# A change to a kernel

A Trainium2 kernel in raw Bass. Each change is traced through the code before it is run; then its result is given, and at the end why.

## The inputs

From the reference program:

~~~python
D_MODEL = 1024
BATCH = 1
SEQ = 512
DEPTH = 2
CHUNK = 64
N_HEADS = 8
HEAD_DIM = 64
ATTN_W = N_HEADS * HEAD_DIM
KV_DIM = HEAD_DIM
IDX_HEADS = 4
IDX_DIM = 64
TOPK_MAX = 256
Q_BLOCK = 128
SSM_W = D_MODEL - ATTN_W
SSM_GROUP = 16
SSM_GROUPS = SSM_W // SSM_GROUP
SSM_STATE = 64
SCAN_BLOCK = 128
DT_MIN = 1e-3
DT_MAX = 1e-1
ROPE_THETA = 500000.0
ROT_DIM = HEAD_DIM // 4
D_FF = 2816
MIX_W = ATTN_W + SSM_W
EPS = 1e-6
N_MOD = 9
IN_COLS = ATTN_W + 2 * KV_DIM + IDX_HEADS * IDX_DIM + IDX_DIM + IDX_HEADS + SSM_W
IN_SPLITS = (
    ATTN_W,
    ATTN_W + KV_DIM,
    ATTN_W + 2 * KV_DIM,
    ATTN_W + 2 * KV_DIM + IDX_HEADS * IDX_DIM,
    ATTN_W + 2 * KV_DIM + IDX_HEADS * IDX_DIM + IDX_DIM,
    ATTN_W + 2 * KV_DIM + IDX_HEADS * IDX_DIM + IDX_DIM + IDX_HEADS,
)
kernel_name = 'hybrid_dsa_s5_macaron_adaln'
~~~

The reference program's inputs, by name, type and shape:

~~~text
x: float32 [1, 512, 1024]
c: float32 [1, 1024]
positions: int32 [1, 512]
mod_w: float32 [2, 1024, 9216]
mod_b: float32 [2, 9216]
norm_g: float32 [2, 3, 1024]
ffn1_w1: float32 [2, 1024, 2816]
ffn1_w3: float32 [2, 1024, 2816]
ffn1_w2: float32 [2, 2816, 1024]
ffn2_w1: float32 [2, 1024, 2816]
ffn2_w3: float32 [2, 1024, 2816]
ffn2_w2: float32 [2, 2816, 1024]
w_in: float32 [2, 1024, 1476]
w_out: float32 [2, 1024, 1024]
attn_gain: float32 [2, 512]
ssm_gain: float32 [2, 512]
ssm_a_re: float32 [2, 32, 64]
ssm_a_im: float32 [2, 32, 64]
ssm_log_dt: float32 [2, 32]
ssm_b_re: float32 [2, 32, 64, 16]
ssm_b_im: float32 [2, 32, 64, 16]
ssm_c_re: float32 [2, 32, 16, 64]
ssm_c_im: float32 [2, 32, 16, 64]
ssm_d: float32 [2, 32, 16]
glu_w: float32 [2, 512, 512]
glu_b: float32 [2, 512]
final_g: float32 [1024]
~~~

## The kernel

This version passes the check below. Parts that the changes do not touch are left out, as marked.

~~~python
from contextlib import ExitStack
import numpy as np
import concourse.bass as bass
from concourse import mybir
F32 = mybir.dt.float32
F32R = mybir.dt.float32r
I32 = mybir.dt.int32
ALU = mybir.AluOpType
ACT = mybir.ActivationFunctionType
ds = bass.ds
P = 128
DEPTH = 2
D = 1024
KT = D // P
SEQ = 512
QB = SEQ // P
F = 2816
FT = F // P
# ... lines 19 to 23 left out
SW = 512
ST = SW // P
# ... lines 26 to 31 left out
N_MOD = 9
# ... lines 33 to 44 left out
ROUND = 12582912.0
HALF_PI = 1.5707963267948966
# ... lines 47 to 54 stand in the diff
LAYER_CHUNKS = 2 * FFN_CHUNKS + MIX_CHUNKS
assert LAYER_CHUNKS % RING == 0
# ... lines 57 to 59 left out
MOD_FIRST, MOD_PER = (3, 2), (3, 2)
MOD_BASE, MOD_COUNT = (0, 6 * KT), (6 * KT, 3 * KT)
MOD_CHUNKS = [[[MOD_BASE[e] + i for i in range(MOD_PER[e] * (f - MOD_FIRST[e]), MOD_PER[e] * (f - MOD_FIRST[e] + 1))
                if 0 <= i < MOD_COUNT[e]] for f in range(FT)] for e in range(2)]
MOD_SUM = ({}, {})
for e in range(2):
    for f in range(FT):
# ... lines 67 to 76 stand in the diff
def shape_constants():
    t = np.zeros((P, C_COLS + 4), np.float32)
# ... lines 79 to 95 left out
class Signal:
    def __init__(self, sem, per, start=0):
        self.sem, self.per, self.start = sem, per, start
    def after(self, layer, k):
        return layer * self.per + (self.start + k + 1)
    def at(self, layer, k):
        return self.sem, self.after(layer, k)
class Chain:
    def __init__(self, eng, sem, layer, per):
        self.eng, self.sem, self.base, self.n = eng, sem, layer * per, 0
# ... lines 106 to 110 left out
def trunk(nc, a):
    ctx = ExitStack()
    with ctx:
        def sb(name, shape, dt=F32, at=None):
            return (at or ctx).enter_context(nc.sbuf_tensor(name, shape, dt))
        def sem(name):
            return ctx.enter_context(nc.semaphore(name))
# ... lines 118 to 120 left out
        stage = sb("stage", [P, RING, 1024])
        w_hi = sb("w_hi", [P, RING, 1024], F32R)
        w_lo = sb("w_lo", [P, RING, 1024], F32R)
        mod_stage = sb("mod_stage", [P, MOD_RING, D])
        mod_acc = sb("mod_acc", [P, D])
        tmp_a = sb("tmp_a", [P, 2, SEQ])
        tmp_b = sb("tmp_b", [P, 2, SEQ])
# ... lines 128 to 132 left out
        modb = sb("modb", [P, DEPTH * N_MOD * KT])
        modc = sb("modc", [P, N_MOD, KT])
# ... lines 135 to 149 stand in the diff
        mag_l = sb("mag_l", [P, NQ])
        quads = s5_t[:, 10:12, :].rearrange("p t q -> p (t q)")
# ... lines 152 to 179 stand in the diff
        u_hi, u_lo = (h_hi, h_hi, v_hi), (h_lo, h_lo, v_lo)
        MIX = ExitStack()
        q_t = sb("q_t", [P, AT, SEQ], at=MIX)
# ... lines 183 to 221 left out
        ps = ctx.enter_context(nc.psum_tensor("ps", [P, 8, 512], F32))
        in_shift = [sem(f"in_shift{i}") for i in range(KT)]
        in_scale = [sem(f"in_scale{i}") for i in range(KT)]
        in_x = [sem(f"in_x{b}") for b in range(QB)]
        in_pos, in_vec, in_const, in_c, in_v, in_sel, in_cols = (sem(n) for n in (
# ... lines 227 to 230 left out
        w_split_hi = Signal(sem("w_split_hi"), LAYER_CHUNKS)
        w_split_lo = Signal(sem("w_split_lo"), LAYER_CHUNKS, RING)
        w_used = Signal(sem("w_used"), LAYER_CHUNKS, RING)
# ... lines 234 to 243 stand in the diff
        silu_c = sem("silu_c")
        credits = sem("credits")
        ms_ready = Signal(sem("ms_ready"), 4)
        rstd_ready = Signal(sem("rstd_ready"), 4)
        bcast = Signal(sem("bcast"), 4)
# ... lines 249 to 252 left out
        r_done = Signal(sem("r_done"), 3)
        t_ready = Signal(sem("t_ready"), 3 * KT)
        bias_done = Signal(sem("bias_done"), 3)
        sh_ready = Signal(sem("sh_ready"), 3)
# ... lines 257 to 270 stand in the diff
        z_copy = Signal(sem("z_copy"), 12)
# ... lines 272 to 339 left out
        w2 = [a["ffn1_w2"], a["ffn2_w2"]]
        def tiles(w, layer, k0, k, col, width=P):
            v = w.rearrange("l (k p) n -> l p k n", p=P)
            return v[ds(layer, 1), :, k0:k0 + k, ds(col, width)].rearrange("a p k n -> (a p) k n")
        def settle(eng):
# ... lines 345 to 353 stand in the diff
            total = sum(loads(e) for e in range(c % RING, LAYER_CHUNKS, RING))
            upto = sum(loads(e) for e in range(c % RING, c + 1, RING))
# ... lines 356 to 368 stand in the diff
        def z_bank(t):
# ... lines 370 to 374 left out
        def _(sp):
            def load_w(layer, c, src):
# ... lines 377 to 384 left out
            def load_mod(layer, q):
                src_layer, part = mod_of(layer, q // KT)
                sp.wait_ge(*m_used.at(layer, q - MOD_RING))
                src = a["mod_w"].rearrange("l k n -> (l k) n")[
                    ds(src_layer * D + (q % KT) * P, P), ds(part * D, D)]
                sp.dma_start(mod_stage[:, q % MOD_RING, :], src).then_inc(m_loaded[q % MOD_RING], 16)
            def load_up(layer, ffn, f, c):
                load_w(layer, c, tiles(w1[ffn], layer, 0, KT, f * P))
                load_w(layer, c + 1, tiles(w3[ffn], layer, 0, KT, f * P))
# ... lines 394 to 407 left out
            def following(layer, ffn, m):
                if ffn == 0:
                    return mix_src(layer, m)
                return tiles((w1[0], w3[0])[m], (layer + 1) % DEPTH, 0, KT, 0)
            sp.dma_start(c_row[:], a["c"].rearrange("o (k p) -> (o k) p", p=P)).then_inc(in_c, 16)
            sp.dma_start(ident[:], a["consts"][:, C_ID:C_ID + P]).then_inc(in_const, 16)
# ... lines 414 to 433 stand in the diff
                        for g2 in range(2):
                            v = a["ssm_log_dt"][ds(l, 1)].rearrange("o (m t i) -> t o m i", t=2, i=GI)[g2]
                            sp.dma_start(s5_ldt[g2 * NS:(g2 + 1) * NS, :].rearrange("p (m i) -> p m i", i=GI),
                                         v.rearrange("o m i -> (o m) i").partition_broadcast(NS)).then_inc(s5_in.sem, 16)
# ... lines 438 to 463 stand in the diff
                            v = a[name][ds(l, 1)].rearrange("o (m t i) c p -> o (i c) m t p", t=2, i=GI)
                            v = v.rearrange("o q m t p -> (o q) m t p")
                            for g2 in range(2):
                                sp.dma_start(c_raw[:, i, :, g2 * NS:(g2 + 1) * NS], v[:, :, g2, :]).then_inc(mix_in.sem, 16)
# ... lines 468 to 480 left out
            for b in range(QB):
                sp.wait_ge(out_copy_d, b + 1)
                sp.dma_start(a["out"].rearrange("o (b p) d -> (o b) p d", p=P)[b, :, SW:D], o_n[:, b, 1, :]).then_inc(out_dma[1], 16)
            sp.wait_ge(out_dma[1], 16 * QB)
        @block.scalar
        def _(act):
            def split_hi(layer, c):
                n = chunk_size(c)
                act.wait_ge(w_loaded[c % RING], slot_loaded(layer, c))
                used(act, layer, c - RING)
# ... lines 491 to 497 stand in the diff
                nc.scalar.activation(dst, x[:, n, :], ACT.Square).then_inc(sq_done.sem, 1)
            def scaled_hi(layer, k3, n):
                if n == 0:
                    act.wait_ge(*a_ready.at(layer, k3))
                nc.scalar.activation(u_hi[k3][:, n, :], x[:, n, :], ACT.Copy, scale=a_col[:, n:n + 1]).then_inc(u_hi_done.sem, 1)
            def norm_hi(layer, k3, shift_part, c, r_sb, ring, row):
                act.wait_ge(*bcast.at(layer, (0, 1, 3)[k3]))
                nc.scalar.activation(r_sb, ps[:, 7, :], ACT.Copy).then_inc(r_done.sem, 1)
                for k in range(KT):
# ... lines 507 to 509 left out
                    nc.scalar.activation(h_hi[:, k, :], ring[:, k % 4, :], ACT.Identity,
                                         bias=modc[:, shift_part, k:k + 1]).then_inc(h_hi_done.sem, 1)
                    if k == 5:
                        used(act, layer, c)
                        nc.scalar.activation(row, ps[0:2, ROW_BANK[k3], 0:2 * P], ACT.Copy).then_inc(row_done.sem, 1)
# ... lines 515 to 519 left out
            act.dma_start(vraw[64:72, 0, :], a["ssm_gain"].rearrange("l (k p) -> (l k) p", p=P)).then_inc(in_v, 16)
# ... lines 521 to 528 stand in the diff
            for n in range(KT):
                scaled_hi(0, 0, n)
            def rope_sines():
                act.wait_ge(rope_angle, 1)
                nc.scalar.activation(rope_s[:], rope_a[:, 0, :], ACT.Sin).then_inc(rope_sin, 1)
                nc.scalar.activation(rope_c[:], rope_a[:, 1, :], ACT.Sin).then_inc(rope_sin, 1)
            def s5_parameters(l):
                act.wait_ge(*s5_sel.at(l, 0))
                nc.scalar.activation(s5_a[:].rearrange("p t q -> p (t q)"), ps[:, 6, 16:16 + 2 * NQ], ACT.Copy).then_inc(s5_act.sem, 1)
                act.wait_ge(s5_in.sem, 64 * l + 64)
                nc.scalar.activation(s5_t[:, 0, :], s5_ldt[:], ACT.Exp).then_inc(s5_act.sem, 1)
            def s5_exp_sin(l):
                act.wait_ge(*s5_vec.at(l, 0))
                nc.scalar.activation(s5_t[:, 3, :], s5_t[:, 1, :], ACT.Exp).then_inc(s5_act.sem, 1)
                nc.scalar.activation(mag_l[:], s5_t[:, 1, :], ACT.Exp, scale=float(L)).then_inc(s5_act.sem, 1)
                act.wait_ge(*s5_vec.at(l, 1))
                nc.scalar.activation(s5_t[:, 6:8, :].rearrange("p t q -> p (t q)"),
# ... lines 546 to 577 stand in the diff
                    if t < 2:
                        act.wait_ge(*first_scaled.at(l, 1 + t))
                        nc.scalar.activation(z_t[:, t, :], z_t[:, t, :], ACT.Identity, bias=bias_col[:, t:t + 1]).then_inc(z_copy.sem, 1)
# ... lines 581 to 718 left out
                for n in range(ST):
# ... lines 720 to 722 left out
                    nc.scalar.activation(tmp_a[:, n % 2, :], ps[:, n, :], ACT.Tanh, scale=0.5,
                                         bias=half_bias[:, n:n + 1]).then_inc(glu_act.sem, 1)
# ... lines 725 to 731 left out
                for n in range(ST):
                    act.wait_ge(*ssm_f.at(l, n))
                    nc.scalar.activation(h_hi[:, AT + n, :], tmp_a[:, n % 2, :], ACT.Copy).then_inc(ssm_hi.sem, 1)
                for n in range(KT):
                    split_hi(l, m0 + 16 + n + AHEAD)
                    squares(l, KT + n)
                    scaled_hi(l, 2, n)
            for l in range(DEPTH):
# ... lines 740 to 746 stand in the diff
            act.wait_ge(*rstd_ready.at(DEPTH, 0))
            for b in range(QB):
                nc.scalar.activation(o_n[:, b, 0, :], ps[:, out_bank(b, 0), :], ACT.Copy, scale=rstd[:, b:b + 1]).then_inc(out_copy, 1)
# ... lines 750 to 753 left out
        def _(dve):
            V = nc.vector
            def split_lo(layer, c):
                n = chunk_size(c)
                dve.wait_ge(*w_split_hi.at(layer, c))
                V.tensor_tensor(w_lo[:, c % RING, 0:n], stage[:, c % RING, 0:n],
                                w_hi[:, c % RING, 0:n].bitcast(F32), ALU.subtract).then_inc(w_split_lo.sem, 1)
            def partition_sums(layer, j, acc, bank):
# ... lines 762 to 767 left out
            def mod_chunk(layer, q):
                s, k = q % MOD_RING, q % KT
                chunk = mod_stage[:, s, :]
# ... lines 771 to 774 left out
                else:
                    i = V.scalar_tensor_tensor(out=mod_acc[:], in0=chunk, scalar=c_silu[:, k:k + 1],
                                               in1=mod_acc[:], op0=ALU.mult, op1=ALU.add)
                i.then_inc(m_used.sem, 1)
                if k == KT - 1:
# ... lines 780 to 786 stand in the diff
                    i = V.tensor_tensor(modc[q, part, :], ps[q, 7, r:D // QUAD:P // QUAD],
                                        modb[q, ds(bias_layer * (N_MOD * KT) + part * KT, KT)], ALU.add)
                i.then_inc(mod_done.sem, 1)
            def rms(layer, idx, width, step):
                V.tensor_scalar(ms[:], ps[:, 6, 0:QB], 1.0 / width, EPS, ALU.mult, ALU.add).then_inc(ms_ready.sem, 1)
            def norm_scale(layer, k3, step):
                scale_part, shift_part = ((1, 0), (4, 3), (7, 6))[k3]
                dve.wait_ge(*mod_done.at(layer, scale_part - 2))
                step(V.tensor_copy(sh2[:, :, 0], modc[:, shift_part, :]))
                V.tensor_tensor(sh2[:, :, 1], modc[:, shift_part, :], sh2[:, :, 0].bitcast(F32), ALU.subtract).then_inc(sh_ready.sem, 1)
            def norm_column(layer, k3):
                V.scalar_tensor_tensor(out=a_col[:], in0=modc[:, (1, 4, 7)[k3], :], scalar=1.0,
                                       in1=vcols[:, ds(layer * (3 * KT) + k3 * KT, KT)],
                                       op0=ALU.add, op1=ALU.mult).then_inc(a_ready.sem, 1)
                dve.wait_ge(*a_ready.at(layer, k3))
            def scaled_lo(layer, k3, n):
                dve.wait_ge(*u_hi_done.at(layer, k3 * KT + n))
                V.scalar_tensor_tensor(out=u_lo[k3][:, n, :], in0=x[:, n, :], scalar=a_col[:, n:n + 1],
                                       in1=u_hi[k3][:, n, :].bitcast(F32), op0=ALU.mult, op1=ALU.subtract).then_inc(u_done.sem, 1)
# ... lines 806 to 808 left out
            def norm(layer, k3, c, r_sb, ring):
                shift = modc[:, (0, 3, 6)[k3], :]
                dve.wait_ge(*r_done.at(layer, k3))
                for k in range(KT + 1):
# ... lines 813 to 818 left out
                    if k >= 1:
                        e = k3 * KT + k - 1
                        dve.wait_ge(*h_hi_done.at(layer, e))
# ... lines 822 to 828 stand in the diff
                if n == 0:
                    return
                e = k // KT * (KT - 2) + n - 1
                dve.wait_ge(*sq_done.at(layer, k))
                if n > 1:
                    dve.wait_ge(*sq_sum.at(layer, e - 1))
                V.tensor_tensor(tmp_a[:, 0, :], tmp_a[:, 0, :], tmp_b[:, n % 2, :], ALU.add).then_inc(sq_sum.sem, 1)
# ... lines 836 to 844 stand in the diff
                step(V.tensor_scalar(n, z, INV_2PI, ROUND, ALU.mult, ALU.add))
                step(V.tensor_scalar(n, n, ROUND, None, ALU.subtract))
                step(V.scalar_tensor_tensor(out=r, in0=n, scalar=-TWO_PI_A, in1=z, op0=ALU.mult, op1=ALU.add))
# ... lines 848 to 854 left out
            first = Chain(dve, credits, 0, 0)
            first(V.memset(ones, 1.0), V.memset(mhalf, -0.5))
            V.memset(ms[:, 0:1], 0.0).then_inc(w_split_lo.sem, RING)
            V.memset(ms[:, 1:2], 0.0).then_inc(w_used.sem, RING)
            V.memset(ms[:, 2:3], 0.0).then_inc(m_used.sem, MOD_RING)
            V.memset(ms[:, 3:4], 0.0).then_inc(g_full.sem, 2)
# ... lines 861 to 871 stand in the diff
            def first_shift(k):
                dve.wait_ge(in_shift[k], 16)
                if k == 0:
                    dve.wait_ge(silu_c, 1)
                    first(V.tensor_scalar(mod_acc[:], mod_first[:, 0, k, :], c_silu[:, k:k + 1], None, ALU.mult))
# ... lines 877 to 895 stand in the diff
            def rope_angles():
# ... lines 897 to 904 left out
            def rope_tables():
                dve.wait_ge(rope_sin, 2)
                first(V.tensor_scalar(rope_s[:], rope_s[:], cols[:, 1:2], None, ALU.mult),
                      V.tensor_scalar(rope_c[:], rope_c[:], cols[:, 2:3], cols[:, 3:4], ALU.mult, ALU.add))
# ... lines 909 to 945 left out
            def s5_factor(l, step):
# ... lines 947 to 956 left out
            def ffn_dve(l, ffn):
                c0, f0 = FFN_BASE[ffn], ffn * FT
# ... lines 959 to 1008 stand in the diff
            def mixer_dve(l, step):
                m0 = MIX_BASE
# ... lines 1011 to 1185 left out
                for n in range(ST):
# ... lines 1187 to 1191 left out
                    V.tensor_tensor(h_lo[:, AT + n, :], tmp_a[:, n % 2, :], h_hi[:, AT + n, :].bitcast(F32), ALU.subtract).then_inc(mix_done.sem, 1)
                norm_scale(l, 2, step)
                norm_column(l, 2)
                for n in range(KT):
# ... lines 1196 to 1202 stand in the diff
            for l in range(DEPTH):
                steps[0] = 0
# ... lines 1205 to 1227 left out
        def _(pool):
# ... lines 1229 to 1257 left out
            def s5_rot(l, m, step):
# ... lines 1259 to 1263 left out
                for k in range(6):
                    n = 1 << k
                    e = [en[:, z, k, m * GI:(m + 1) * GI].unsqueeze(2).broadcast_to((P, GI, n)) for z in range(2)]
                    cmul(step, [r[z][:, :, n:2 * n] for z in range(2)], [r[z][:, :, 0:n] for z in range(2)], e,
# ... lines 1268 to 1278 stand in the diff
                pool.wait_ge(*bb_done.at(l, 0))
                def att_power(b):
                    pool.wait_ge(*att_ms.at(l, b))
                    Q.tensor_tensor(att_ss[:, 2:3], att_ss[:, 1:2], mhalf[:, 0:1], ALU.pow).then_inc(att_rs.sem, 1)
# ... lines 1283 to 1295 left out
        def _(pe):
            mm = nc.tensor.matmul
            def split3(out, w, rhs_hi, rhs_lo, first, last):
                hi, lo = w
                mm(out, hi, rhs_hi, start=first, stop=False)
                mm(out, hi, rhs_lo, start=False, stop=False)
                return mm(out, lo, rhs_hi, start=False, stop=last)
            def w_tile(c, k):
                s = slice(k * P, (k + 1) * P)
                return w_hi[:, c % RING, s], w_lo[:, c % RING, s]
            def chunk_ready(layer, c):
                pe.wait_ge(*w_split_lo.at(layer, c))
            def mod_sum(layer, j):
                pe.wait_ge(*acc_ready.at(layer, j))
                pe.wait_ge(*mod_done.at(layer, j - 1))
                mm(ps[:, 7, 0:D // QUAD], sel[:], quads, start=True, stop=True).then_inc(mod_psum.sem, 1)
# ... lines 1312 to 1326 left out
            def first_pair(layer, k3, idx, c):
# ... lines 1328 to 1331 left out
                for k in range(KT):
# ... lines 1333 to 1341 left out
                        rms_bcast(layer, idx)
# ... lines 1343 to 1349 stand in the diff
                    for k in range(KT):
                        i = shift_row(k3, c, k)
                i.then_inc(w_used.sem, 1)
# ... lines 1353 to 1372 left out
            for n in range(KT):
# ... lines 1374 to 1379 left out
                i.then_inc(first_x, 1)
            pe.wait_ge(silu_c, 1)
            pe.wait_ge(in_v, 16 * 5)
            nc.tensor.transpose(ps[:, 6, 0:80], vraw[0:80, 0, :], ident[0:80, 0:80]).then_inc(prologue, 1)
# ... lines 1384 to 1427 stand in the diff
                    if f == 1:
# ... lines 1429 to 1435 left out
            def s5_select(l):
# ... lines 1437 to 1443 left out
            def mixer_pe(l):
                m0 = MIX_BASE
# ... lines 1446 to 1618 left out
                for n in range(ST):
# ... lines 1620 to 1625 left out
                    i.then_inc(w_used.sem, 1)
# ... lines 1627 to 1631 left out
                for n in range(KT):
# ... lines 1633 to 1639 stand in the diff
                            i = split3(ps[:, 4 + n % 2, :], w_tile(c, k), h_hi[:, k, :], h_lo[:, k, :], k == 0, k == KT - 1)
                        i.then_inc(w_used.sem, 1)
# ... lines 1642 to 1666 left out
~~~

## The check

Each version is built for the chip and then run in the instruction-level simulator with its race detector on. The run must end, and the outputs must be finite and agree with the reference within bounds. A version can fail by a data race, a semaphore race, a deadlock, NaN or inf, wrong values, a read of memory that it has not written, or a refusal by the build. The simulator fills memory that was never written with NaN and refuses most reads of bytes that still belong to an earlier tile. The race detector takes semaphore waits and drains, with what follows from them, as order. Queue order serves between TensorE's matmuls and transposes, except in the row-tile case below; on another engine it does not order a compute instruction's write after an earlier compute instruction's read, whatever the distance. It also counts as data races, when nothing orders them, two engines on one PSUM bank and 32-partition quadrant, reads included; two matmuls from different row tiles of one tiling mode into one bank and quadrant; and two Pool instructions in which different Q7 cores both read or both write the same 16 partitions, the cores being counted from each operand's start partition. A wait on an engine's compute instruction covers its earlier compute instructions. Most reads of SBUF or PSUM bytes last written under another tensor's name are refused, padding included.

## Change 1, to the kernel above

~~~diff
--- before.py
+++ after.py
@@ -47,8 +47,12 @@
 RING = 4
 MIX_FIRST = 6
 AHEAD = 2
-DOWN_K = (8, 8, 6)
-FFN_CHUNKS = 2 * FT + KT * len(DOWN_K)
+PARTS = (8, 7, 7)
+FIRST_TILE = (0, 8, 15)
+NP = len(PARTS)
+FFN_CHUNKS = 2 * FT + KT * NP
+X_STEPS = 2 * NP * KT + KT
+X_LAST = ((NP - 1) * KT, NP * KT, NP * KT + KT + (NP - 1) * KT)
 MIX_CHUNKS = 8 + ST + ST + KT
 FFN_BASE = (0, FFN_CHUNKS + MIX_CHUNKS)
 MIX_BASE = FFN_CHUNKS
@@ -67,10 +71,9 @@
         for q in MOD_CHUNKS[e][f]:
             if q % KT == KT - 1:
                 MOD_SUM[e][f + 1] = q // KT
-FIRST_ORDER = (1, 1, 1, 0, 1, 1, 1, 0, 1, 1)
 ROPE_BANKS = ((None, 3), (None, 2), (2, 3), (6, 7), (None, 3), (None, 2), (None, 3), (None, 2))
 DVE_STEPS, POOL_STEPS = 278, 208
-SMALL = 64
+SMALL = 72
 C_ID, C_SWAP, C_RK, C_SRK, C_RKI, C_SRKI, C_SEL = (i * P for i in range(7))
 C_COLS = 7 * P
 QUAD = 32
@@ -135,15 +138,12 @@
         c_silu = sb("c_silu", [P, KT])
         a_col = sb("a_col", [P, KT])
         sh2 = sb("sh2", [P, KT, 2], F32R)
-        bias_col = sb("bias_col", [P, 2])
         gate = sb("gate", [P, 3, KT])
-        half_bias = sb("half_bias", [P, ST])
-        half_gain = sb("half_gain", [P, ST])
         NQ = 4 * GI
         s5_raw = sb("s5_raw", [G, 2, NS])
         s5_ldt = sb("s5_ldt", [P, NQ])
         s5_a = sb("s5_a", [P, 2, NQ])
-        s5_t = sb("s5_t", [P, 14, NQ])
+        s5_t = sb("s5_t", [P, 13, NQ])
         pw = sb("pw", [P, 2, L + 1, NQ])
         en = sb("en", [P, 2, 6, NQ])
         fz = sb("fz", [P, 2, NQ])
@@ -152,28 +152,29 @@
         small = sb("small", [P, SMALL])
         ms, rstd, mhalf, cols, top8, rinv, nmax, ones = (small[:, i:i + n] for i, n in (
             (0, 4), (4, 4), (8, 4), (12, 4), (16, 8), (24, HEADS), (32, 2), (34, 1)))
+        half_bias, half_gain, bias_col = small[:, 54:58], small[:, 58:62], small[:, 62:64]
         att_ss, rsum = small[:, 35:38], small[:, 38:38 + 2 * HEADS].rearrange("p (b h) -> p b h", b=2)
         EARLY = ExitStack()
         x_in = sb("x_in", [P, QB, D], at=EARLY)
         vraw = sb("vraw", [P, 3, P], at=EARLY)
         c_row = sb("c_row", [KT, P], at=EARLY)
+        mod_first = sb("mod_first", [P, 2, KT, D], at=EARLY)
         pos_i = sb("pos_i", [P, SEQ], I32, at=EARLY)
-        mod_first = sb("mod_first", [P, 2, KT, D], at=EARLY)
         EARLY.close()
         FFN = ExitStack()
-        g_hi = sb("g_hi", [P, FT, SEQ], F32R, at=FFN)
-        g_lo = sb("g_lo", [P, FT, SEQ], F32R, at=FFN)
+        g_hi = sb("g_hi", [P, PARTS[0], SEQ], F32R, at=FFN)
+        g_lo = sb("g_lo", [P, PARTS[0], SEQ], F32R, at=FFN)
         FFN.close()
         NORM = ExitStack()
+        sb("norm_pad", [P, 2 * PARTS[0] * SEQ], at=NORM)
+        v_hi = sb("v_hi", [P, KT, SEQ], F32R, at=NORM)
+        v_lo = sb("v_lo", [P, KT, SEQ], F32R, at=NORM)
         row_ffn = sb("row_ffn", [2, 2 * P], at=NORM)
-        sb("norm_pad", [P, SEQ - 2 * P], at=NORM)
         r_ffn = sb("r_ffn", [P, SEQ], at=NORM)
         t_ffn = sb("t_ffn", [P, 4, SEQ], at=NORM)
-        v_hi = sb("v_hi", [P, KT, SEQ], F32R, at=NORM)
-        v_lo = sb("v_lo", [P, KT, SEQ], F32R, at=NORM)
         NORM.close()
         ROPE = ExitStack()
-        sb("rope_pad", [P, 12 * SEQ], at=ROPE)
+        sb("rope_pad", [P, 22 * SEQ], at=ROPE)
         rope_a = sb("rope_a", [P, 2, SEQ], at=ROPE)
         rope_b = sb("rope_b", [P, 2, SEQ], at=ROPE)
         ROPE.close()
@@ -234,10 +235,10 @@
         m_loaded = [sem(f"m_loaded{i}") for i in range(MOD_RING)]
         MODS = N_MOD * KT
         m_used = Signal(sem("m_used"), MODS, MOD_RING)
-        acc_turned = Signal(sem("acc_turned"), 2 * N_MOD, 2)
-        acc_ready = Signal(sem("acc_ready"), N_MOD, 1)
-        mod_psum = Signal(sem("mod_psum"), N_MOD, 1)
-        mod_done = Signal(sem("mod_done"), N_MOD, 1)
+        acc_turned = Signal(sem("acc_turned"), 2 * N_MOD, 4)
+        acc_ready = Signal(sem("acc_ready"), N_MOD, 2)
+        mod_psum = Signal(sem("mod_psum"), N_MOD, 2)
+        mod_done = Signal(sem("mod_done"), N_MOD, 2)
         prologue = sem("prologue")
         rope_angle = sem("rope_angle")
         rope_sin = sem("rope_sin")
@@ -257,14 +258,13 @@
         row_done = Signal(sem("row_done"), 3)
         first_scaled = Signal(sem("first_scaled"), 4)
         first_x = sem("first_x")
-        first_scale = sem("first_scale")
         h_hi_done = Signal(sem("h_hi_done"), 3 * KT)
         h_done = Signal(sem("h_done"), 3 * KT)
         silu_done = Signal(sem("silu_done"), 2 * FT)
         g_full = Signal(sem("g_full"), 2 * FT, 2)
         g_hi_done = Signal(sem("g_hi_done"), 2 * FT)
         g_done = Signal(sem("g_done"), 2 * FT, 2)
-        x_new = Signal(sem("x_new"), 3 * KT, KT + 2)
+        x_new = Signal(sem("x_new"), X_STEPS, KT + 2)
         sq_done = Signal(sem("sq_done"), 3 * KT, KT)
         sq_sum = Signal(sem("sq_sum"), 3 * (KT - 2), KT - 2)
         ssq = Signal(sem("ssq"), 3, 1)
@@ -345,9 +345,12 @@
             eng.sem_inc(settled, 1)
         def used(eng, layer, c):
             eng.wait_ge(*w_used.at(layer, c))
-        def projected(eng, layer, e):
-            n = e % KT
-            used(eng, layer, MIX_BASE + 16 + n if e // KT == 1 else FFN_BASE[e // (2 * KT)] + 2 * FT + 3 * n + 2)
+        def part_of(f):
+            return sum(f >= b for b in FIRST_TILE[1:])
+        def up_chunk(ffn, f):
+            return FFN_BASE[ffn] + 2 * f + KT * part_of(f)
+        def down_chunk(ffn, p, n):
+            return FFN_BASE[ffn] + 2 * (FIRST_TILE[p] + PARTS[p]) + KT * p + n
         def loads(c):
             return 2 if c % LAYER_CHUNKS in (MIX_BASE + 2, MIX_BASE + 3) else 1
         def slot_loaded(layer, c):
@@ -356,13 +359,12 @@
             return 16 * total * layer + 16 * upto
         def mod_of(layer, j):
             return (layer, j + 2) if j < N_MOD - 2 else ((layer + 1) % DEPTH, j + 2 - N_MOD)
-        def down_chunk(j):
-            return sum(DOWN_K[:j]), DOWN_K[j]
         def chunk_size(c):
             c %= LAYER_CHUNKS
-            for b in FFN_BASE:
-                if b + 2 * FT <= c < b + FFN_CHUNKS:
-                    return DOWN_K[(c - b - 2 * FT) % 3] * P
+            for ffn in range(2):
+                for p in range(NP):
+                    if down_chunk(ffn, p, 0) <= c < down_chunk(ffn, p, KT):
+                        return PARTS[p] * P
             if MIX_BASE + 8 + ST <= c < MIX_BASE + 8 + 2 * ST:
                 return ST * P
             return KT * P
@@ -414,20 +416,16 @@
             for b in range(QB):
                 sp.dma_start(x_in[:, b, :], a["x"].rearrange("o (b p) d -> p (o b) d", p=P)[:, b, :]).then_inc(in_x[b], 16)
             first_w = a["mod_w"][0].rearrange("(k p) n -> p k n", p=P)
-            part = [0, 0]
-            for z in FIRST_ORDER:
-                k = part[z]
-                sp.dma_start(mod_first[:, z, k, :], first_w[:, k, z * D:(z + 1) * D]).then_inc((in_shift, in_scale)[z][k], 16)
-                part[z] += 1
+            for k in range(KT):
+                sp.dma_start(mod_first[:, 1, k, :], first_w[:, k, D:2 * D]).then_inc(in_scale[k], 16)
             load_w(0, 0, tiles(w1[0], 0, 0, KT, 0))
             load_w(0, 1, tiles(w3[0], 0, 0, KT, 0))
-            for k in range(part[0], KT):
+            for k in range(KT):
                 sp.dma_start(mod_first[:, 0, k, :], first_w[:, k, 0:D]).then_inc(in_shift[k], 16)
             sp.dma_start(cols[:], a["consts"][:, C_COLS:C_COLS + 4]).then_inc(in_cols, 16)
             sp.dma_start(sel[:], a["consts"][:, C_SEL:C_SEL + P]).then_inc(in_sel, 16)
             for l in range(DEPTH):
                 for ffn in range(2):
-                    c0 = FFN_BASE[ffn]
                     if ffn == 0:
                         for i, name in enumerate(("ssm_a_re", "ssm_a_im")):
                             sp.dma_start(s5_raw[:, i, :], a[name][ds(l, 1)].rearrange("o g p -> (o g) p")).then_inc(s5_in.sem, 16)
@@ -438,26 +436,26 @@
                     if ffn == 1:
                         sp.wait_ge(*hs_done.at(l, 3))
                         settle(sp)
-                    for f in range(FT):
-                        c = c0 + 2 * (f + 1)
-                        if f < FT - 1:
-                            load_up(l, ffn, f + 1, c)
+                    for p in range(NP):
+                        for f in range(FIRST_TILE[p], FIRST_TILE[p] + PARTS[p]):
+                            if f + 1 < FIRST_TILE[p] + PARTS[p]:
+                                load_up(l, ffn, f + 1, up_chunk(ffn, f + 1))
+                            else:
+                                for n in range(AHEAD):
+                                    load_w(l, down_chunk(ffn, p, n), tiles(w2[ffn], l, FIRST_TILE[p], PARTS[p], n * P))
+                            for q in MOD_CHUNKS[ffn][f]:
+                                load_mod(l, q)
+                        for n in range(AHEAD, KT):
+                            load_w(l, down_chunk(ffn, p, n), tiles(w2[ffn], l, FIRST_TILE[p], PARTS[p], n * P))
+                        if p + 1 < NP:
+                            load_up(l, ffn, FIRST_TILE[p + 1], up_chunk(ffn, FIRST_TILE[p + 1]))
                         else:
-                            for j in range(2):
-                                load_w(l, c + j, tiles(w2[ffn], l, *down_chunk(j), 0))
-                        for q in MOD_CHUNKS[ffn][f]:
-                            load_mod(l, q)
-                    b0 = c0 + 2 * FT
-                    for n in range(KT):
-                        for e in range(3 * n + AHEAD, 3 * n + AHEAD + 3):
-                            if e < 3 * KT:
-                                load_w(l, b0 + e, tiles(w2[ffn], l, *down_chunk(e % 3), (e // 3) * P))
-                            else:
-                                load_w(l, b0 + e, following(l, ffn, e - 3 * KT))
+                            for m in range(AHEAD):
+                                load_w(l, down_chunk(ffn, p, KT) + m, following(l, ffn, m))
                     if ffn == 0:
                         for m in range(AHEAD, MIX_FIRST):
                             load_w(l, MIX_BASE + m, mix_src(l, m))
-                        projected(sp, l, KT - 1)
+                        used(sp, l, down_chunk(0, NP - 1, KT - 1))
                         for i in range(5):
                             sp.dma_start(swaps[:, i, :], a["consts"][:, (i + 1) * P:(i + 2) * P]).then_inc(mix_in.sem, 16)
                         for i, name in enumerate(("ssm_c_re", "ssm_c_im")):
@@ -491,7 +489,7 @@
                 nc.scalar.activation(w_hi[:, c % RING, 0:n], stage[:, c % RING, 0:n], ACT.Copy).then_inc(w_split_hi.sem, 1)
             def squares(layer, k):
                 n = k % KT
-                act.wait_ge(*x_new.at(layer, k))
+                act.wait_ge(*x_new.at(layer, X_LAST[k // KT] + n if k >= 0 else k))
                 if n >= 3:
                     act.wait_ge(*sq_sum.at(layer, k // KT * (KT - 2) + n - 3))
                 dst = tmp_b[:, n % 2, :] if n else tmp_a[:, 0, :]
@@ -521,8 +519,12 @@
             act.dma_start(vraw[72:80, 0, :], a["glu_b"].rearrange("l (k p) -> (l k) p", p=P)).then_inc(in_v, 16)
             act.wait_ge(prologue, 1)
             nc.scalar.activation(c_silu[:], ps[:, 6, 80:88], ACT.Silu).then_inc(silu_c, 1)
-            for k in range(KT):
-                squares(0, k - KT)
+            for n in range(KT):
+                act.wait_ge(first_x, n + 1)
+                nc.scalar.activation(x[:, n, :], ps[:, n % 4, :], ACT.Copy).then_inc(x_new.sem, 1)
+                if n:
+                    squares(0, n - 1 - KT)
+            squares(0, -1)
             for c in range(AHEAD):
                 split_hi(0, c)
             act.dma_start(pos_i[:], a["positions"].partition_broadcast(P).rearrange("p o t -> p (o t)")).then_inc(in_pos, 16)
@@ -546,32 +548,34 @@
                                      s5_t[:, 4:6, :].rearrange("p t q -> p (t q)"), ACT.Sin).then_inc(s5_act.sem, 1)
             def ffn_act(l, ffn):
                 c0, f0 = FFN_BASE[ffn], ffn * FT
-                for f in range(FT):
-                    for j in range(2):
-                        split_hi(l, c0 + 2 * (f + 1) + j)
-                    if f == 0:
-                        norm_hi(l, 2 * ffn, 6 * ffn, c0, r_ffn[:], t_ffn, row_ffn[:])
-                        act.wait_ge(*first_scaled.at(l, 3 * ffn))
-                        nc.scalar.activation(tmp_a[:, 0, :], tmp_a[:, 0, :], ACT.Silu, bias=bias_col[:, 0:1]).then_inc(silu_done.sem, 1)
-                    else:
-                        used(act, l, c0 + 2 * f + 1)
-                        nc.scalar.activation(tmp_a[:, f % 2, :], ps[:, 2 * (f % 2), :], ACT.Silu).then_inc(silu_done.sem, 1)
-                    if l == 0 and ffn == 0 and f == 2:
-                        rope_sines()
-                    act.wait_ge(*g_full.at(l, f0 + f))
-                    nc.scalar.activation(g_hi[:, f, :], tmp_b[:, f % 2, :], ACT.Copy).then_inc(g_hi_done.sem, 1)
-                for n in range(KT):
-                    for e in range(3 * n + AHEAD, 3 * n + AHEAD + 3):
-                        split_hi(l, c0 + 2 * FT + e)
-                    if ffn == 0 and n == 0:
-                        s5_parameters(l)
-                    if ffn == 0 and n == 2:
-                        s5_exp_sin(l)
-                    squares(l, 2 * KT * ffn + n)
-                    if ffn == 0:
-                        scaled_hi(l, 1, n)
-                    elif l + 1 < DEPTH:
-                        scaled_hi(l + 1, 0, n)
+                for p in range(NP):
+                    for f in range(FIRST_TILE[p], FIRST_TILE[p] + PARTS[p]):
+                        c = up_chunk(ffn, f)
+                        for j in range(2):
+                            split_hi(l, c + AHEAD + j)
+                        if f == 0:
+                            norm_hi(l, 2 * ffn, 6 * ffn, c0, r_ffn[:], t_ffn, row_ffn[:])
+                            act.wait_ge(*first_scaled.at(l, 3 * ffn))
+                            nc.scalar.activation(tmp_a[:, 0, :], tmp_a[:, 0, :], ACT.Silu, bias=bias_col[:, 0:1]).then_inc(silu_done.sem, 1)
+                        else:
+                            used(act, l, c + 1)
+                            nc.scalar.activation(tmp_a[:, f % 2, :], ps[:, 2 * (f % 2), :], ACT.Silu).then_inc(silu_done.sem, 1)
+                        if l == 0 and ffn == 0 and f == 2:
+                            rope_sines()
+                        act.wait_ge(*g_full.at(l, f0 + f))
+                        nc.scalar.activation(g_hi[:, f - FIRST_TILE[p], :], tmp_b[:, f % 2, :], ACT.Copy).then_inc(g_hi_done.sem, 1)
+                    for n in range(KT):
+                        split_hi(l, down_chunk(ffn, p, n) + AHEAD)
+                        if ffn == 0 and p == 0 and n == 0:
+                            s5_parameters(l)
+                        if ffn == 0 and p == 0 and n == 2:
+                            s5_exp_sin(l)
+                        if p == NP - 1:
+                            squares(l, 2 * KT * ffn + n)
+                            if ffn == 0:
+                                scaled_hi(l, 1, n)
+                            elif l + 1 < DEPTH:
+                                scaled_hi(l + 1, 0, n)
             def mixer_act(l):
                 m0 = MIX_BASE
                 def z_tile(t):
@@ -740,7 +744,7 @@
                 ffn_act(l, 0)
                 mixer_act(l)
                 ffn_act(l, 1)
-            act.wait_ge(*x_new.at(DEPTH - 1, 3 * KT - 1))
+            act.wait_ge(*x_new.at(DEPTH - 1, X_STEPS - 1))
             for n in range(1, KT, 2):
                 nc.scalar.activation(o_t[:, n, :], x[:, n, :], ACT.Copy, scale=vcols[:, 48 + n:49 + n]).then_inc(out_fa, 1)
             act.wait_ge(out_tr, KT)
@@ -780,7 +784,7 @@
                     dve.wait_ge(*m_used.at(layer, q))
                     partition_sums(layer, q // KT, mod_acc, 4)
             def mod_out(layer, j):
-                bias_layer, part = mod_of(layer, j) if j >= 0 else (layer, 0)
+                bias_layer, part = mod_of(layer, j) if j >= 0 else (layer, -1 - j)
                 dve.wait_ge(*mod_psum.at(layer, j))
                 for r in range(P // QUAD):
                     q = slice(r * QUAD, (r + 1) * QUAD)
@@ -822,7 +826,7 @@
                         V.scalar_tensor_tensor(out=h_lo[:, k - 1, :], in0=ring[:, (k - 1) % 4, :], scalar=shift[:, k - 1:k],
                                                in1=h_hi[:, k - 1, :].bitcast(F32), op0=ALU.add, op1=ALU.subtract).then_inc(h_done.sem, 1)
                 used(dve, layer, c + 1)
-                V.tensor_copy(bias_col[:], ps[:, 6, 8:10]).then_inc(bias_done.sem, 1)
+                V.tensor_copy(bias_col, ps[:, 6, 8:10]).then_inc(bias_done.sem, 1)
                 dve.wait_ge(*bias_done.at(layer, k3))
             def add_squares(layer, k):
                 n = k % KT
@@ -836,9 +840,8 @@
             def gates(layer, k3, gate_part, gate_scale):
                 dve.wait_ge(*mod_done.at(layer, gate_part - 2))
                 return V.tensor_scalar(gate[:, k3, :], modc[:, gate_part, :], gate_scale, None, ALU.mult)
-            def update(layer, k3, n):
-                e = k3 * KT + n
-                projected(dve, layer, e)
+            def update(layer, k3, n, chunk):
+                used(dve, layer, chunk)
                 V.scalar_tensor_tensor(out=x[:, n, :], in0=ps[:, 4 + n % 2, :], scalar=gate[:, k3, n:n + 1],
                                        in1=x[:, n, :], op0=ALU.mult, op1=ALU.add).then_inc(x_new.sem, 1)
             def reduce_angle(step, z, n, r):
@@ -861,11 +864,6 @@
             V.memset(rstd[:, 3:4], 0.0).then_inc(g_done.sem, 2)
             V.memset(rstd[:, 0:1], 0.0).then_inc(x_new.sem, 2)
             first(V.memset(rstd[:, 2:3], 0.0))
-            for n in range(KT):
-                dve.wait_ge(first_x, n + 1)
-                V.tensor_copy(x[:, n, :], ps[:, n % 4, :]).then_inc(x_new.sem, 1)
-                if 2 <= n:
-                    add_squares(0, n - 1 - KT)
             dve.wait_ge(prologue, 4)
             first(V.tensor_copy(vcols[:], ps[:, 6, 0:88]), V.tensor_copy(modb[:, 0:72], ps[:, 6, 128:200]),
                   V.tensor_copy(modb[:, 72:144], ps[:, 6, 256:328]))
@@ -877,19 +875,23 @@
                 else:
                     first(V.scalar_tensor_tensor(out=mod_acc[:], in0=mod_first[:, 0, k, :], scalar=c_silu[:, k:k + 1],
                                                  in1=mod_acc[:], op0=ALU.mult, op1=ALU.add))
-            for k in range(2):
-                first_shift(k)
-            for c in range(AHEAD):
-                split_lo(0, c)
-            dve.wait_ge(first_scale, 1)
-            first(V.tensor_tensor(modc[:, 1, :], ps[:, 7, 0:KT], modb[:, KT:2 * KT], ALU.add))
+            dve.wait_ge(silu_c, 1)
+            for k in range(KT):
+                dve.wait_ge(in_scale[k], 16)
+                if k == 0:
+                    first(V.tensor_scalar(mod_acc[:], mod_first[:, 1, k, :], c_silu[:, k:k + 1], None, ALU.mult))
+                else:
+                    first(V.scalar_tensor_tensor(out=mod_acc[:], in0=mod_first[:, 1, k, :], scalar=c_silu[:, k:k + 1],
+                                                 in1=mod_acc[:], op0=ALU.mult, op1=ALU.add))
+            partition_sums(0, -2, mod_acc, 4)
+            mod_out(0, -2)
+            dve.wait_ge(*mod_done.at(0, -2))
             norm_column(0, 0)
             for n in range(KT):
                 scaled_lo(0, 0, n)
+                first_shift(n)
                 if n == 1:
                     norm_roots(0, 0, 0)
-                if n >= 2:
-                    first_shift(n)
             partition_sums(0, -1, mod_acc, 2)
             mod_out(0, -1)
             norm_scale(0, 0, first)
@@ -959,50 +961,53 @@
                 settle(dve)
                 step = Chain(dve, dve_step, l, DVE_STEPS)
                 step.n = steps[0]
-                for f in range(FT):
-                    for j in range(2):
-                        split_lo(l, c0 + 2 * (f + 1) + j)
-                    for q in MOD_CHUNKS[ffn][f]:
-                        mod_chunk(l, q)
-                    if f == 0:
-                        norm(l, 2 * ffn, c0, r_ffn[:], t_ffn)
-                        V.tensor_tensor(tmp_a[:, 0, :], ps[:, 0, :], r_ffn[:], ALU.mult).then_inc(first_scaled.sem, 1)
-                        step(V.tensor_tensor(tmp_b[:, 0, :], ps[:, 1, :], r_ffn[:], ALU.mult))
-                        dve.wait_ge(*silu_done.at(l, f0))
-                        V.scalar_tensor_tensor(out=tmp_b[:, 0, :], in0=tmp_b[:, 0, :], scalar=bias_col[:, 1:2],
-                                               in1=tmp_a[:, 0, :], op0=ALU.add, op1=ALU.mult).then_inc(g_full.sem, 1)
-                        dve.wait_ge(*g_hi_done.at(l, f0))
-                        V.tensor_tensor(g_lo[:, 0, :], tmp_b[:, 0, :], g_hi[:, 0, :].bitcast(F32), ALU.subtract).then_inc(g_done.sem, 1)
-                        continue
-                    if l == 0 and ffn == 0 and f == 2:
-                        rope_angles()
-                    if l == 0 and ffn == 0 and f == 3:
-                        rope_tables()
-                    dve.wait_ge(*silu_done.at(l, f0 + f))
-                    dve.wait_ge(*g_done.at(l, f0 + f - 2))
-                    V.tensor_tensor(tmp_b[:, f % 2, :], tmp_a[:, f % 2, :], ps[:, 2 * (f % 2) + 1, :], ALU.mult).then_inc(g_full.sem, 1)
-                    dve.wait_ge(*g_hi_done.at(l, f0 + f))
-                    V.tensor_tensor(g_lo[:, f, :], tmp_b[:, f % 2, :], g_hi[:, f, :].bitcast(F32), ALU.subtract).then_inc(g_done.sem, 1)
-                    if f in MOD_SUM[ffn]:
-                        mod_out(l, MOD_SUM[ffn][f])
-                step(gates(l, 2 * ffn, 8 if ffn else 2, 0.5))
                 last = ffn == 1 and l + 1 == DEPTH
                 following = (l, 1) if ffn == 0 else (l + 1, 0)
-                if not last:
-                    norm_scale(*following, step)
-                    norm_column(*following)
-                for n in range(KT):
-                    for e in range(3 * n + AHEAD, 3 * n + AHEAD + 3):
-                        split_lo(l, c0 + 2 * FT + e)
-                    if n:
-                        add_squares(l, 2 * ffn * KT + n - 1)
-                    update(l, 2 * ffn, n)
-                    if not last:
-                        scaled_lo(*following, n)
-                    if FT + n in MOD_SUM[ffn]:
-                        mod_out(l, MOD_SUM[ffn][FT + n])
-                    if ffn == 0 and 1 <= n <= 4:
-                        (s5_angles, s5_powers, s5_rotations, s5_factor)[n - 1](l, step)
+                for p in range(NP):
+                    for f in range(FIRST_TILE[p], FIRST_TILE[p] + PARTS[p]):
+                        c = up_chunk(ffn, f)
+                        if l == 0 and ffn == 0 and f == 0:
+                            dve.wait_ge(*w_split_lo.at(0, AHEAD - 1))
+                        for j in range(2):
+                            split_lo(l, c + AHEAD + j)
+                        for q in MOD_CHUNKS[ffn][f]:
+                            mod_chunk(l, q)
+                        if f == 0:
+                            norm(l, 2 * ffn, c0, r_ffn[:], t_ffn)
+                            V.tensor_tensor(tmp_a[:, 0, :], ps[:, 0, :], r_ffn[:], ALU.mult).then_inc(first_scaled.sem, 1)
+                            step(V.tensor_tensor(tmp_b[:, 0, :], ps[:, 1, :], r_ffn[:], ALU.mult))
+                            dve.wait_ge(*silu_done.at(l, f0))
+                            V.scalar_tensor_tensor(out=tmp_b[:, 0, :], in0=tmp_b[:, 0, :], scalar=bias_col[:, 1:2],
+                                                   in1=tmp_a[:, 0, :], op0=ALU.add, op1=ALU.mult).then_inc(g_full.sem, 1)
+                            dve.wait_ge(*g_hi_done.at(l, f0))
+                            V.tensor_tensor(g_lo[:, 0, :], tmp_b[:, 0, :], g_hi[:, 0, :].bitcast(F32), ALU.subtract).then_inc(g_done.sem, 1)
+                            continue
+                        if l == 0 and ffn == 0 and f == 2:
+                            rope_angles()
+                        if l == 0 and ffn == 0 and f == 3:
+                            rope_tables()
+                        dve.wait_ge(*silu_done.at(l, f0 + f))
+                        dve.wait_ge(*g_done.at(l, f0 + f - 2))
+                        V.tensor_tensor(tmp_b[:, f % 2, :], tmp_a[:, f % 2, :], ps[:, 2 * (f % 2) + 1, :], ALU.mult).then_inc(g_full.sem, 1)
+                        dve.wait_ge(*g_hi_done.at(l, f0 + f))
+                        V.tensor_tensor(g_lo[:, f - FIRST_TILE[p], :], tmp_b[:, f % 2, :],
+                                        g_hi[:, f - FIRST_TILE[p], :].bitcast(F32), ALU.subtract).then_inc(g_done.sem, 1)
+                        if f in MOD_SUM[ffn]:
+                            mod_out(l, MOD_SUM[ffn][f])
+                    if p == 0:
+                        step(gates(l, 2 * ffn, 8 if ffn else 2, 0.5))
+                    if p == NP - 1 and not last:
+                        norm_scale(*following, step)
+                        norm_column(*following)
+                    for n in range(KT):
+                        split_lo(l, down_chunk(ffn, p, n) + AHEAD)
+                        if p == NP - 1 and n:
+                            add_squares(l, 2 * ffn * KT + n - 1)
+                        update(l, 2 * ffn, n, down_chunk(ffn, p, n))
+                        if p == NP - 1 and not last:
+                            scaled_lo(*following, n)
+                        if ffn == 0 and p == 0 and 1 <= n <= 4:
+                            (s5_angles, s5_powers, s5_rotations, s5_factor)[n - 1](l, step)
                 if not last:
                     norm_roots(*following, 1 if ffn == 0 else 0)
                 steps[0] = step.n
@@ -1196,7 +1201,7 @@
                     split_lo(l, m0 + 16 + n + AHEAD)
                     if n:
                         add_squares(l, KT + n - 1)
-                    update(l, 1, n)
+                    update(l, 1, n, m0 + 16 + n)
                     scaled_lo(l, 2, n)
                 norm_roots(l, 2, 3)
             steps = [0]
@@ -1268,11 +1273,20 @@
                          pool_t[:, 0:GI * n].rearrange("p (i j) -> p i j", i=GI))
                 ready(l, 3 * m + 2, step)
             pool.wait_ge(credits, 3)
+            for n in range(1, KT - 1):
+                e = n - 1 - (KT - 2)
+                pool.wait_ge(*sq_done.at(0, n - KT))
+                if n > 1:
+                    pool.wait_ge(*sq_sum.at(0, e - 1))
+                Q.tensor_tensor(tmp_a[:, 0, :], tmp_a[:, 0, :], tmp_b[:, n % 2, :], ALU.add).then_inc(sq_sum.sem, 1)
+            for c in range(AHEAD):
+                pool.wait_ge(*w_split_hi.at(0, c))
+                Q.tensor_tensor(w_lo[:, c, :], stage[:, c, :], w_hi[:, c, :].bitcast(F32), ALU.subtract).then_inc(w_split_lo.sem, 1)
             for l in range(DEPTH):
                 step = Chain(pool, pool_step, l, POOL_STEPS)
                 power(l, 0)
                 power(l, 1)
-                projected(pool, l, KT - 1)
+                used(pool, l, down_chunk(0, NP - 1, KT - 1))
                 settle(pool)
                 Q.memset(toep[:], 0.0).then_inc(toep0.sem, 1)
                 pool.wait_ge(*ct_done.at(l, 2))
@@ -1343,7 +1357,6 @@
                     if not late:
                         i = shift_row(k3, c, k)
                 if late:
-                    pe.wait_ge(in_sel, 16)
                     pe.wait_ge(*r_done.at(0, 0))
                     mod_sum(0, -1)
                     pe.wait_ge(*sh_ready.at(layer, k3))
@@ -1384,44 +1397,34 @@
             pe.wait_ge(in_vec, 32)
             for l in range(DEPTH):
                 nc.tensor.transpose(ps[:, 6, (l + 1) * P:(l + 1) * P + 72], vraw[0:72, 1 + l, :], ident[0:72, 0:72]).then_inc(prologue, 1)
-            for k in range(KT):
-                pe.wait_ge(in_scale[k], 16)
-                for n in range(KT):
-                    i = mm(ps[:, 7, n:n + 1], mod_first[:, 1, k, n * P:(n + 1) * P], c_silu[:, k:k + 1],
-                           start=(k == 0 and n == 0), stop=(k == KT - 1 and n == KT - 1), skip_group_check=True)
-            i.then_inc(first_scale, 1)
+            pe.wait_ge(in_sel, 16)
+            mod_sum(0, -2)
             pe.wait_ge(credits, 6)
             def ffn_pe(l, ffn):
                 c0, f0 = FFN_BASE[ffn], ffn * FT
                 first_pair(l, 2 * ffn, 3 * ffn, c0)
-                for f in range(1, FT):
-                    tile_pe(l, ffn, f)
-                    if ffn == 0 and f == 2:
-                        pe.wait_ge(*bias_done.at(l, 0))
-                        s5_select(l)
-                    if f in MOD_SUM[ffn]:
-                        mod_sum(l, MOD_SUM[ffn][f])
-                for n in range(KT):
-                    e = 2 * ffn * KT + n
-                    if n < KT:
-                        pe.wait_ge(*x_new.at(l, e - 2))
-                        for j in range(3):
-                            c = c0 + 2 * FT + 3 * n + j
-                            chunk_ready(l, c)
-                            k0, kn = down_chunk(j)
-                            for k in range(kn):
-                                if n == 0:
-                                    pe.wait_ge(*g_done.at(l, f0 + k0 + k))
-                                i = split3(ps[:, 4 + n % 2, :], w_tile(c, k), g_hi[:, k0 + k, :], g_lo[:, k0 + k, :],
-                                           k0 + k == 0, k0 + k == FT - 1)
-                            i.then_inc(w_used.sem, 1)
-                        if FT + n in MOD_SUM[ffn]:
-                            mod_sum(l, MOD_SUM[ffn][FT + n])
+                for p in range(NP):
+                    for f in range(max(1, FIRST_TILE[p]), FIRST_TILE[p] + PARTS[p]):
+                        tile_pe(l, ffn, f)
+                        if ffn == 0 and f == 2:
+                            pe.wait_ge(*bias_done.at(l, 0))
+                            s5_select(l)
+                        if f in MOD_SUM[ffn]:
+                            mod_sum(l, MOD_SUM[ffn][f])
+                    for n in range(KT):
+                        c = down_chunk(ffn, p, n)
+                        pe.wait_ge(*x_new.at(l, ffn * (NP * KT + KT) + p * KT + n - 2))
+                        chunk_ready(l, c)
+                        for k in range(PARTS[p]):
+                            if n == 0:
+                                pe.wait_ge(*g_done.at(l, f0 + FIRST_TILE[p] + k))
+                            i = split3(ps[:, 4 + n % 2, :], w_tile(c, k), g_hi[:, k, :], g_lo[:, k, :], k == 0, k == PARTS[p] - 1)
+                        i.then_inc(w_used.sem, 1)
                 if ffn == 1 and l + 1 == DEPTH:
                     feature_sums(l, 2, False)
                     feature_sums(l, 2, True)
             def tile_pe(l, ffn, f):
-                c = FFN_BASE[ffn] + 2 * f
+                c = up_chunk(ffn, f)
                 chunk_ready(l, c + 1)
                 pe.wait_ge(*g_full.at(l, ffn * FT + f - 2))
                 for k in range(KT):
@@ -1633,7 +1636,7 @@
                     if n < KT:
                         c = m0 + 16 + n
                         chunk_ready(l, c)
-                        pe.wait_ge(*x_new.at(l, KT + n - 2))
+                        pe.wait_ge(*x_new.at(l, NP * KT + n - 2))
                         for k in range(KT):
                             if n == 0 and k >= AT:
                                 pe.wait_ge(*mix_done.at(l, k - AT))
~~~

### Trace

1. The hunks, in order.
- Constants: `PARTS = (8, 7, 7)`, `X_STEPS`, `X_LAST`, `SMALL` 72.
- Buffers: `bias_col`, `half_bias` and `half_gain` move into `small`; `s5_t` has 13 rows; `g_hi`/`g_lo` have 8 tiles; the EARLY, NORM and ROPE overlays shift.
- Semaphores: the mod signals start at 2 (`acc_turned` 4); `first_scale` goes; `x_new` gets `X_STEPS`.
- Chunk maps: `part_of`, `up_chunk`, `down_chunk`, `chunk_size`.
- SP: new load order.
- ACT: `squares` index; the x copies out of banks 0-3 move here; FFN loop by parts.
- DVE: `mod_out`, `update`, first scale on DVE, FFN loop by parts.
- Pool: first square sums and `w_lo` chunks 0 and 1.
- PE: `mod_sum(0, -2)`, FFN loop by parts, mixer `x_new` index.

2. Chunk numbering. `FFN_CHUNKS` = 44 + 24 = 68, and a layer has 160 chunks, divisible by 4. Part 0: up 0..15, down 16..23. Part 1 starts at `up_chunk(8)` = 24; its down chunks are 38..45. Part 2: up 46..59, down 60..67. ACT and DVE split two ahead: at f=7, c=14 gives 16 and 17; at down n=6 and 7 they give 24 and 25. SP issues the same sequence. `chunk_size` gives 1024, 896 and 896. It closes.

3. Can `x_new` miscount? Updates per layer: 24 + 8 + 24 = 56. PE waits for index `ffn*32 + p*8 + n - 2`, so bank 4 or 5 was read two steps earlier. At p=1, n=0 that is index 6, part 0's last update out of bank 4. `X_LAST` = 16, 24, 48 names the final updates. DVE's read of x[n] in the next part follows PE's `w_used`, which followed a later `x_new`. It closes.

4. Is `g_hi[:, 0, :]` overwritten while part 0's down matmuls read it? ACT writes it at f=8 after `g_full(8)`. That needs `silu_done(8)`, which needs `w_used` of chunk 25, issued by PE after all part 0 down matmuls. Matmuls complete in program order. DVE's `g_lo` write has the same chain, and its `tmp_b` reuse waits for `g_done(f-2)`. It closes.

5. Mod sums now fall between down phases. MOD_SUM keys for ffn 0 are 6, 9, 11, 14, 17, 19; for ffn 1 they are 6, 10, 14. None reaches FT, so the removed `FT + n` branches were empty. At f=8 DVE turns `mod_acc` starting at bank 4 after its own update reads. `dve.wait_ge(*m_used.at(layer, q))` waits for a later DVE instruction and covers them. The next down matmul waits for `g_done` of the part's last tile, later on DVE. Gates at p=0 need j=0 or j=6, each done at f=6. The users of `s5_t` rows 10:12 are partly left out; among the printed s5 accesses, ACT writes only rows 0, 3 and 6:8.

6. Overlays, in KiB. EARLY: `x_in` 0-16, `vraw` 16-17.5, `c_row` to 18, `mod_first` 18-82, `pos_i` 82-84. NORM: pad 0-32, `v_hi` 32-48, `v_lo` 48-64, row 64-65, `r_ffn` 65-67, `t_ffn` 67-75. ROPE: 44-52. `r_ffn` covers scale weights that DVE read before `norm_column`, and ACT's write follows `bcast`, which follows DVE's `norm_roots`. `v_hi` is not live at the rope stage. The mixer tensors under 32-64 are left out. In `small`, `rsum` ends at 54 with 8 heads, and the three new views fill 54..63. No overlap.

7. First scale. `partition_sums(0, -2)` brings `acc_ready` to 1; PE waits `acc_ready.at(0,-2)` = 1 and `mod_done.at(0,-3)` = 0. `mod_out` picks part `-1-j` = 1. `norm_column` follows a wait for `mod_done` = 1. The shift is j=-1, `mod_done` = 2, and the next layer's value 9+2 equals j=8's after(0,8) = 11. `in_sel` is loaded with nothing that blocks SP before it. It closes.

8. Pool. It adds squares n=1..6, waiting for `sq_done` = n+1 and for its own last sum. It writes `w_lo` 0 and 1 after `credits` ≥ 3, which follows the DVE start increment of `w_split_lo` by 4. Its two increments give 5 and 6; DVE waits for `w_split_lo.at(0, 1)` = 6 before its own first. Two engines share the semaphore, but in a fixed order.

9. The same question for `x_new`, now raised by ACT in the prologue. The start credit is still DVE's: `V.memset(rstd[:, 0:1], 0.0).then_inc(x_new.sem, 2)`. ACT waits for `prologue` 1, then `first_x`, then issues `nc.scalar.activation(x[:, n, :], ...).then_inc(x_new.sem, 1)`. Those waits are on PE transposes fed by DMAs. No printed line before the copy makes ACT wait for `credits` or anything else of DVE's; lines 515-519 and the first PE lines are left out.

10. Does a wait become ambiguous? At n=1 ACT has issued two increments and enters `squares(0, -8)`, which waits for `x_new` ≥ -8 + 10 + 1 = 3. If DVE's 2 comes first, ACT's first copy meets the wait. If ACT's two come first, the count is 2 and DVE's increment takes it to 4 and meets it. The data is safe either way, since 3 is unreachable without both DVE's credit and the first copy, and later waits inherit this. Yet on the printed lines the two increments are unordered and either can be the one that meets the wait. Before the change both came from DVE, so one queue ordered them. The other moved semaphore in step 8 has its fence, and PE likewise waits for `credits` 6 before its first `w_used` increment.

11. Deadlock? Before `pe.wait_ge(silu_c, 1)`, `c_row` must already be transposed for ACT's Silu, and ACT's copies free banks 0-3 after that. The exact place of that transpose is left out, but no circle is visible. ACT's square n waits for Pool's sum n-2, which needs square n-2. It closes.

12. Weighing. Data ordering, indices and space come out consistent. The one exposed place is `x_new`: on the printed lines DVE's start credit of 2 and ACT's first copies are unordered, and the wait for 3 can be met by either. It is met in the prologue, ahead of everything else. The doubt is whether a hidden ACT or PE wait orders them, or whether the detector accepts the sum because all the needed increments are forced. The forecast is a semaphore race on `x_new`, with a pass as the close alternative.

Verdict before the run: it fails with a semaphore race (chance of passing: 45 in 100).

### Result

The version passed the check. It also gave the right result on a Trainium2 chip.

## Why change 1 passed

A near version failed with a data race:

~~~text
RaceCondition: Single-core race (core 0)
WRITE(r_ffn) without proper synchronization with prior op READ(mod_first) which is DVE instruction #37, but this WRITE is only synchronized with DVE instructions through #34.
[cut]
~~~

From that version to this one:

~~~diff
--- before.py
+++ after.py
@@ -168,9 +168,9 @@
         NORM = ExitStack()
         sb("norm_pad", [P, 2 * PARTS[0] * SEQ], at=NORM)
+        v_hi = sb("v_hi", [P, KT, SEQ], F32R, at=NORM)
+        v_lo = sb("v_lo", [P, KT, SEQ], F32R, at=NORM)
         row_ffn = sb("row_ffn", [2, 2 * P], at=NORM)
         r_ffn = sb("r_ffn", [P, SEQ], at=NORM)
         t_ffn = sb("t_ffn", [P, 4, SEQ], at=NORM)
-        v_hi = sb("v_hi", [P, KT, SEQ], F32R, at=NORM)
-        v_lo = sb("v_lo", [P, KT, SEQ], F32R, at=NORM)
         NORM.close()
         ROPE = ExitStack()
~~~

The easiest place to break was the NORM overlay over `mod_first`. In KiB, `x_in`, `vraw` and `c_row` fill 0-18, so `mod_first[:, 0]` (shift) is at 18-50 and `mod_first[:, 1]` (scale) at 50-82. With the 32 KiB `norm_pad` followed by `v_hi` and `v_lo`, `row_ffn` starts at 64, `r_ffn` lies at 65-67 and `t_ffn` at 67-75: scale weights only. DVE reads all of those before `norm_column(0, 0)`, hence before `norm_roots(0, 0, 0)` at n=1. ACT's write of `r_ffn` waits for `bcast`, which comes after those roots.

The near version put `v_hi` and `v_lo` last, so `r_ffn` lay at 33-35, over shift tiles k=3 and k=4. `first_shift(n)` reads them at n=3 and n=4, after the roots and after `scaled_lo(0, 0, 2)`, the last DVE instruction that `bcast` covers, so `bcast` does not cover them. The message says exactly that: `WRITE(r_ffn)` against `READ(mod_first)`, DVE #37, synchronized only through #34. That #37 is one of these two reads is likely; the message names no k.

The deciding rule, stated by the check, is that a wait on an engine's compute instruction covers its earlier compute instructions, not its later ones. `v_hi` and `v_lo` do overlay shift weights at 32-50, but their first use is the third norm's, in the mixer.

The trace in hindsight. Step 10 went wrong. It took `V.memset(rstd[:, 0:1], 0.0).then_inc(x_new.sem, 2)` and ACT's `.then_inc(x_new.sem, 1)` as a race because either may arrive last, and step 12 let that decide. The arithmetic printed shows otherwise. When ACT waits for square n, with n below 7, it has issued n+2 copies, and the threshold is n+3; before square 7 it has issued all 8. Without DVE's 2 that value is unreachable; with it, n+1 copies are needed. At the last square the value is 10, which needs all 8 copies and the 2. Whichever increment arrives last, the wait proves the same set: the credit and copies 0 to n. Step 10 noted that 3 is unreachable without both, then assumed without checking that arrival order alone makes a fault. The pass shows that the checker raised nothing here; it does not show by which rule.

Step 6 had the right reason for the pass but ranked it below this suspicion. Step 5 closed bank 4 with a wrong reason: at n=0 PE waits for `g_done` tile by tile, so before a part's first down matmul it waits for the `g_done` of the part's first tile, not of its last. What stands before that matmul in PE's program order is each `mod_sum` of the part, with its wait for `acc_ready`; the keys 6, 9, 11, 14, 17, 19 and 6, 10, 14 put every turn's `mod_sum` ahead of the down phase that follows it. The other counts recheck: 68 and 160 chunks, 56 `x_new` steps, `X_LAST` 16, 24, 48.

To carry over. When overlaid buffers are moved or a read loop is reordered, compute which slice of the old tensor each new buffer covers, and check that the slice's last read comes before the instruction whose signal releases the new write. When two engines raise one semaphore, ask whether each threshold proves the same set of increments in every arrival order.
